# A change to a kernel

A Trainium2 kernel in raw Bass for eight cores. Each change is traced through the code before it is run; then its result is given, and at the end why.

## The inputs

From the reference program:

~~~python
D_MODEL = 1024
BATCH = 1
SEQ = 2048
DEPTH = 1
MIX_WIDTH = D_MODEL
HGRN_WIDTH = D_MODEL // 2
HGRN_EXPAND = 128
HGRN_HEADS = HGRN_WIDTH // HGRN_EXPAND
HGRN_DV = HGRN_WIDTH // HGRN_HEADS
HGRN_CHUNK = 64
FOX_WIDTH = MIX_WIDTH - HGRN_WIDTH
FOX_HEAD_DIM = 64
FOX_HEADS = FOX_WIDTH // FOX_HEAD_DIM
Q_BLOCK = 128
D_FF = 4 * D_MODEL
NORM_EPS = 1e-6
SPLIT_SIZES = (HGRN_WIDTH, HGRN_WIDTH, HGRN_WIDTH, HGRN_WIDTH,
               FOX_WIDTH, FOX_WIDTH, FOX_WIDTH, FOX_HEADS)
IN_COLS = sum(SPLIT_SIZES)
SPLIT_POINTS = tuple(int(v) for v in np.cumsum(SPLIT_SIZES)[:-1])
kernel_name = "hymba_hgrn2_fox_hybrid"
_drawn_inputs = setup_inputs
def setup_inputs(seed: int = 0) -> dict:
    key = jax.random.key(seed)
    ks = jax.random.split(key, 12)
    f32 = jnp.float32
    x = jax.random.normal(ks[0], (BATCH, SEQ, D_MODEL), f32)
    lower_bounds = 0.1 * jax.random.normal(ks[1], (DEPTH, HGRN_WIDTH), f32)
    norm1_w = 1.0 + 0.02 * jax.random.normal(ks[2], (DEPTH, D_MODEL), f32)
    w_in = jax.random.normal(ks[3], (DEPTH, D_MODEL, IN_COLS), f32) * D_MODEL ** -0.5
    fox_f_bias = jax.random.uniform(ks[4], (DEPTH, FOX_HEADS), f32, minval=0.0, maxval=3.0)
    q_norm_w = 1.0 + 0.02 * jax.random.normal(ks[5], (DEPTH, FOX_HEAD_DIM), f32)
    k_norm_w = 1.0 + 0.02 * jax.random.normal(ks[6], (DEPTH, FOX_HEAD_DIM), f32)
    hgrn_norm_w = 1.0 + 0.02 * jax.random.normal(ks[7], (DEPTH, HGRN_DV), f32)
    w_out = jax.random.normal(ks[8], (DEPTH, MIX_WIDTH, D_MODEL), f32) * MIX_WIDTH ** -0.5
    norm2_w = 1.0 + 0.02 * jax.random.normal(ks[9], (DEPTH, D_MODEL), f32)
    w_up = jax.random.normal(ks[10], (DEPTH, D_MODEL, D_FF), f32) * D_MODEL ** -0.5
    w_down = jax.random.normal(ks[11], (DEPTH, D_FF, D_MODEL), f32) * D_FF ** -0.5
    return {"x": x, "lower_bounds": lower_bounds, "norm1_w": norm1_w, "w_in": w_in,
            "fox_f_bias": fox_f_bias, "q_norm_w": q_norm_w, "k_norm_w": k_norm_w,
            "hgrn_norm_w": hgrn_norm_w, "w_out": w_out, "norm2_w": norm2_w,
            "w_up": w_up, "w_down": w_down}
def setup_inputs(seed=0):
    import zlib
    import numpy as np
    out = dict(_drawn_inputs(seed))
    spreads = {}
    factors = {'q_norm_w': 8.0, 'k_norm_w': 8.0, 'hgrn_norm_w': 6.681, 'norm2_w': 3.372}
    for name, (base, spread) in spreads.items():
        noise = np.random.default_rng([zlib.crc32(name.encode()), seed]).standard_normal(out[name].shape)
        drawn = base * np.exp(spread * noise) if base else spread * noise
        out[name] = __import__('jax').numpy.asarray(drawn.astype(out[name].dtype))
    for name, factor in factors.items():
        out[name] = (out[name] * factor).astype(out[name].dtype)
    return out
~~~

## The kernel

This version passes the check below. Parts that the changes do not touch are left out, as marked.

~~~python
from contextlib import ExitStack
import concourse.bass as bass
from concourse import mybir
F32 = mybir.dt.float32
F32R = mybir.dt.float32r
ALU = mybir.AluOpType
ACT = mybir.ActivationFunctionType
AX = mybir.AxisListType
CORES = 8
P = 128
BANK = 512
S = 2048
DM = 1024
DT = DM // P
TT = S // P
OWN = TT // CORES
EARLIER = TT - OWN
HH = 4
# ... lines 19 to 47 left out
LAST = TT - 2
JOBS = [(g, n) for g in (HQ, HG, FQ, HF0, FK, FV) for n in range(OWN)] + [(g, n) for n in range(OWN, LAST) for g in (FK, FV)]
JOBS += [(g, n) for g in (FK, FV) for n in range(LAST, TT)] + [(HI, n) for n in range(OWN)]
# ... lines 51 to 67 left out
ROWS = [(0, part) for part in range(PARTS)] + [(1, part) for part in range(PARTS // 2, PARTS)]
# ... lines 69 to 124 left out
        self.within, self.q_decayed = sb("within", [P, HH, OWN, P]), sb("q_decayed", [P, HH, OWN * P])
# ... lines 126 to 270 left out
class WithinOwn:
# ... lines 272 to 428 left out
    def pe_levels(self, pe, h, chunk):
        n, t = OWN * h + chunk, slice(chunk * P, (chunk + 1) * P)
        pe.wait_ge(self.ql_done, 8 * h + 8)
        pe.wait_ge(self.kl_done, 8 * h + 8)
        pe.wait_ge(self.masked_done, n)
        for lvl in range(LV):
            m = self.nc.tensor.matmul(self.level_ps[:, lvl, :], self.kl[:, lvl, t], self.ql[:, lvl, t], start=True, stop=True)
        m.then_inc(self.a_ready, 1)
# ... lines 437 to 449 left out
class HeadKeys:
# ... lines 451 to 454 left out
    def load_queries(self, sp, h):
        pair, dims = h // 2, slice(h % 2 * FD, (h % 2 + 1) * FD)
        src = self.q_in.rearrange("(part pair) p t -> pair p part t", part=2)[pair][dims]
        for half in range(2):
            sp.dma_start(self.q[half * FD:(half + 1) * FD].bitcast(F32), src).then_inc(self.q_loaded, 16)
    def load(self, sp, h, cols=slice(0, S)):
        pair, dims = h // 2, slice(h % 2 * FD, (h % 2 + 1) * FD)
        for part in range(2):
            sp.dma_start(self.kst[part * FD:(part + 1) * FD, cols].bitcast(F32),
                         self.k_in[part * FH // 2 + pair][dims, cols]).then_inc(self.kst_loaded, 16)
def first_pass(nc, c, ctx, block, tiles, arena, head_keys, inp, q_out, k_out, v_out, cum_out):
# ... lines 466 to 471 left out
    misc = c.banks[:, VALUE_BANKS[LAST][1]]
    within = WithinOwn(nc, c, ctx, arena, level_ps, small_ps, misc[:, LAST_AT:LAST_AT + HH * OWN], kdt,
                       arena.late("p_last", [P, HH, OWN]))
# ... lines 475 to 498 left out
    def turns_at(n):
        if n >= LAST:
            return (TURNS + n - 1,)
        return (TURNS + n - 2, TURNS + n - 1) if n % 2 else ()
    def part_of(n):
        h, part = divmod(n - OWN, 3)
        return (h, part) if h < HH else (None, None)
    @block.sync
    def _(sp):
# ... lines 508 to 544 left out
        for n in range(OWN, LAST):
# ... lines 546 to 551 left out
        store_turn(TURNS + LAST - 1)
# ... lines 553 to 559 left out
        store_turn(TURNS + LAST)
        tiles.load(sp, SECOND)
        load_group(sp, c, inp["weights"], HF, (2, 3))
        store_v(LAST)
# ... lines 564 to 569 left out
    def _(pool):
# ... lines 571 to 615 left out
        for n in range(OWN, TT):
            h, part = part_of(n)
            if part in (0, 1):
                within.pool_keys(pool, h, (within.FIRST, within.SECOND)[part])
# ... lines 620 to 623 left out
    def _(act):
# ... lines 625 to 690 left out
        for n in range(OWN, TT):
            h, part = part_of(n)
# ... lines 693 to 695 left out
            if part == 0:
                within.act_exponents(act, h, within.FIRST)
            elif part == 1:
# ... lines 699 to 705 left out
            if part == 2:
                within.act_key(act, h)
            if part == 2 and h + 1 < HH:
# ... lines 709 to 721 left out
    def _(dve):
# ... lines 723 to 862 left out
        for n in range(OWN, TT):
            h, part = part_of(n)
            if part == 0:
                within.dve_sums(dve, h)
            if part in (0, 1):
                within.dve_differences(dve, h, (within.FIRST, within.SECOND)[part])
# ... lines 869 to 872 left out
            if part in (0, 1):
                within.dve_queries(dve, h, (within.FIRST, within.SECOND)[part])
            done = (h, 0) if part == 2 else ((n - OWN) // 3 - 1, 1) if n >= OWN + 3 and (n - OWN) % 3 == 0 else None
            if done:
                within.dve_masked(dve, *done)
            if n == TT - 1:
                cut_lo(nc, dve, c, HI, (0, 1))
            norm_heads(FK, n)
            for r in turns_at(n):
                low_turn(r)
            if done:
                within.dve_within(dve, *done)
            if n < LAST:
                value(n)
        tiles.cut_lo(dve, TT)
        cut_lo(nc, dve, c, HI, (2, 3))
        value(LAST)
        low_turn(TURNS + TT - 1)
        value(TT - 1)
        gate_biased()
        tiles.cut_lo(dve, TT + 1)
        gate_sums()
        cut_lo(nc, dve, c, HF, (0,))
        inputs(0)
        cut_lo(nc, dve, c, HF, (1,))
        tiles.cut_lo(dve, SECOND)
        dve.wait_ge(gl_pe, 1)
        within.dve_last(dve)
        gate_padded()
        cut_lo(nc, dve, c, HF, (2,))
        inputs(1)
        cut_lo(nc, dve, c, HF, (3,))
        within.dve_states(dve)
    @block.tensor
    def _(pe):
        def job(g, n, ds=range(DT)):
            j = JOB[(g, n)]
            if ds[0] == 0 and LEFT[j] is not None:
                pe.wait_ge(c.acc_free, LEFT[j] + 1)
            if g == FV:
                m = tiles.product_halves(pe, c, [c.banks[:, bank, 0:cols.stop - cols.start] for bank, cols in zip(VALUE_BANKS[n], VALUE_COLS)],
                                         g, n, n == 0, ds)
            else:
                m = tiles.product(pe, c, acc[j], g, n + TT if g == HI else n, n == 0, ds)
            if ds[-1] == DT - 1:
                m.then_inc(c.acc_ready, 1)
        def turn(r):
            pe.wait_ge(normed_done, r + 1)
            if r >= 2:
                pe.wait_ge(turn_out, r - 1)
            for pair in range(PAIRS):
                at = slice(pair * P, (pair + 1) * P)
                m = nc.tensor.transpose(turn_ps[:, r % 2, at], normed[:, r % 2, at], c.ident[:])
            m.then_inc(turn_ready, 1)
        def gate_products():
            pe.wait_ge(gl_dve, 5)
            within.pe_last(pe)
            nc.tensor.matmul(misc[:, 0:P], later[:], gate[:].rearrange("p h n -> p (h n)"), start=True, stop=False)
            nc.tensor.matmul(misc[:, 0:P], c.ones[:], sums_ex[:].rearrange("p h n -> p (h n)"), start=False, stop=True).then_inc(gl_pe, 1)
        pe.wait_ge(c.pool_made, 4)
        for _ in range(WARMING):
            nc.tensor.matmul(turn_ps[:, 0, 0:P], c.ones[:], c.ones[:], start=True, stop=True)
        for g, k in PAIR_ORDER[:PAIRS * (FK + 1)]:
            for n in range(OWN):
                job(g, n, range(2 * k, 2 * k + 2))
            if (g, k) == (FQ, 2):
                pe.wait_ge(c.pool_made, 13)
                pe.wait_ge(c.acc_free, JOB[(HQ, 0)] + 1)
                within.turn_tokens(pe, 0)
            elif (g, k) == (HF0, 1):
                pe.wait_ge(c.acc_free, JOB[(HQ, 1)] + 1)
                within.turn_tokens(pe, 1)
            elif (g, k) == (HF0, PAIRS - 1):
                turn(0)
            elif (g, k) == (FK, 1):
                turn(1)
        pe.wait_ge(ff_ready, 1)
        job(FV, 0)
        job(FV, 1, range(DT // 2))
        turn(TURNS)
        pe.wait_ge(f_step, 2)
        within.turn_tokens(pe, OWN)
        job(FV, 1, range(DT // 2, DT))
        pe.wait_ge(f_step, 4)
        within.turn_tokens(pe, OWN + 1)
# ... lines 958 to 971 stand in the diff
            job(FK, n)
            turn(TURNS + n - 1)
        job(FV, LAST)
        pe.wait_ge(within.masked_done, OWN * HH)
        job(FV, TT - 1, range(DT // 2))
        turn(TURNS + TT - 1)
        job(FV, TT - 1, range(DT // 2, DT))
        job(HI, 0)
        job(HI, 1, range(DT // 2))
        gate_products()
        job(HI, 1, range(DT // 2, DT))
        pe.wait_ge(c.acc_free, len(JOBS) - 1)
        tiles.product(pe, c, c.banks[:, 0], HF, SECOND, True, range(DT // 4))
        pe.wait_ge(gl_dve, 6)
        nc.tensor.transpose(misc[:, P:2 * P], cb[:], c.ident[:]).then_inc(gl_pe, 1)
        tiles.product(pe, c, c.banks[:, 0], HF, SECOND, True, range(DT // 4, DT // 2))
        pe.wait_ge(c.acc_free, len(JOBS))
        within.pe_states(pe)
ST_RING = 3
STEPS = 2 * FH
MIXES = [[(t, d) for d in (4, 5, 6)] for t in (0, 1)] + [[(t, d) for d in range(4)] for t in (1, 0)] + [[(0, 7), (1, 7)]]
QUARTERS = [(t, k) for k in range(CW) for t in range(OWN)]
USES = [(kind, h, r) for h in range(FH - 1) for kind in ("score", "turn") for r in range(PIECES)]
USES += [("mix", 0, 0), ("score", FH - 1, 0), ("score", FH - 1, 1), ("mix", 0, 1)] + [("score", FH - 1, r) for r in range(2, PIECES)]
USES += [("turn", FH - 1, k) for k in range(PIECES)]
USES += [("mix", 0, j) for j in (2, 3, 4)] + [("quarter", 0, j) for j in range(len(QUARTERS))]
USE = {use: i for i, use in enumerate(USES)}
def second_pass(nc, c, ctx, block, tiles, arena, head_keys, inp, v_in, cum_in, out):
    def sb(name, shape, dt=F32, over=None, skip=0):
        return arena.put("a_" + name, shape, dt, over=over and "a_" + over, skip=skip)
    def sem(name):
        return ctx.enter_context(nc.semaphore("a_" + name))
    f, lnf = sb("f", [P, BANK]), sb("lnf", [P, BANK])
    key, v = sb("key", [P, 2, BANK]), sb("v", [P, 2, BANK])
    lnf_hi, lnf_lo = sb("lnf_hi", [P, 2, BANK], F32R), sb("lnf_lo", [P, 2, BANK], F32R)
    kd = sb("kd", [P, BANK])
    kst, q, kst_loaded, q_loaded = head_keys.kst, head_keys.q, head_keys.kst_loaded, head_keys.q_loaded
    v_raw, vcat = sb("v_raw", [P, TT, 2, FD]), sb("vcat", [P, TT, 2, FD], F32R)
    cb_own = sb("cb_own", [P, 1, BANK])
    cb = sb("cb", [P, 1, S])
    pt_hi, pt_lo = sb("pt_hi", [P, 2, BANK], F32R), sb("pt_lo", [P, 2, BANK], F32R)
    ot = sb("ot", [P, OWN * P])
    p = sb("p", [P, OWN * S])
    low = sb("low", [P, OWN, PARTS])
    total, recip = sb("total", [P, FH, OWN]), sb("recip", [P, FH, OWN])
    rec_ss, rec_rstd = sb("rec_ss", [P, OWN, HH]), sb("rec_rstd", [P, OWN, HH])
    ss, rstd_sq = sb("ss", [P, OWN, CW]), sb("rstd_sq", [P, OWN])
    first, between = sb("first", [1, 2, BANK], over="p", skip=4 * (ROW_AT[1] + S)), sb("between", [P, HH])
    x = arena.put("a_x", [P, OWN, DM], over="x_raw")
    mt_hi, mt_lo = (arena.put("a_mt_" + n, [P, OWN, DT, P], F32R, over="x_" + n) for n in ("hi", "lo"))
    u_hi, u_lo = (arena.put("a_u_" + n, [P, 2, HT, OWN * P], F32R, over="x_" + n) for n in ("hi", "lo"))
    y, yw = arena.put("a_y", [P, OWN, DM], over="kst"), sb("yw", [P, OWN, DM], over="vcat")
    w2, mix = sb("w2", [P, DM], over="v_raw"), sb("mix", [P, OWN, BANK], over="v_raw", skip=4 * DM)
    ht_hi, ht_lo = sb("ht_hi", [P, DT, OWN * P], F32R, over="key"), sb("ht_lo", [P, DT, OWN * P], F32R, over="lnf_hi")
    relu, junk = sb("relu", [P, 2, BANK], over="f"), sb("junk", [P, BANK], over="kd")
    c.w_hi.append(sb("w_hi2", [P, DT, BANK], F32R, over="p"))
    c.w_lo.append(sb("w_lo2", [P, DT, BANK], F32R, over="cb"))
    acc = [c.banks[:, k] for k in range(2)]
    o_ps, e_ps, state_ps = (c.banks[:, k] for k in range(2, 5))
    st = [c.banks[:, 5 + k] for k in range(ST_RING)]
    rec_ps = {1: e_ps, 0: state_ps}
    out_ps = {(0, 0): acc[0], (1, 0): acc[1], (1, 1): e_ps, (0, 1): state_ps}
    up_ps = [o_ps, *(st[USE[("quarter", 0, j)] % ST_RING] for j in (1, 2, 3))]
    sig_done, f_step, f_done, key_done, ln_done, lnf_hi_done, lnf_lo_done, e_ready, e_done, kd_done, state_done, v_done = (
        sem(n) for n in ("sig_done", "f_step", "f_done", "key_done", "ln_done", "lnf_hi_done", "lnf_lo_done", "e_ready",
                         "e_done", "kd_done", "state_done", "v_done"))
    (cb_loaded, own_loaded, sums_masked, v_loaded, v_hi, v_cut, s_ready, scored, p_ready, t_ready, t_hi, t_lo, pv_done, o_copied,
     fold_ready, folded, recip_done, fin) = (sem(n) for n in (
         "cb_loaded", "own_loaded", "sums_masked", "v_loaded", "v_hi", "v_cut", "s_ready", "scored", "p_ready", "t_ready",
         "t_hi", "t_lo", "pv_done", "o_copied", "fold_ready", "folded", "recip_done", "fin"))
    first_done, carried, total_ready, total_read, newer_read = (sem(n) for n in (
        "first_done", "carried", "total_ready", "total_read", "newer_read"))
    (s0_done, s1_done, rec_ready, rec_squared, rec_summed, rec_root, mixed, mt_ready, mt_hi_done, mt_lo_done, x_in, w2_in, added,
     weighed, squared, rstd_step, h_ready, ht_hi_done, ht_lo_done, relu_done, sq_done, u_hi_done, u_lo_done, down_last, out_ready,
     out_stored) = (sem(n) for n in (
         "s0_done", "s1_done", "rec_ready", "rec_squared", "rec_summed", "rec_root", "mixed", "mt_ready", "mt_hi_done", "mt_lo_done",
         "x_own_in", "w2_in", "added", "weighed", "squared", "rstd_step", "h_ready", "ht_hi_done", "ht_lo_done", "relu_done",
         "sq_done", "u_hi_done", "u_lo_done", "down_last", "out_ready", "out_stored"))
    def probabilities(qt, at, end):
        return p[:, ROW_AT[qt] + at:ROW_AT[qt] + end]
    def turn_blocks(k):
        if k < BOTH:
            return [(qt, BETWEEN + 1 + 2 * k + j) for j in range(2) for qt in range(OWN)]
        return [(0, HT * (k - BOTH) + j) for j in range(HT)]
# ... lines 1056 to 1307 left out
    def _(dve):
# ... lines 1309 to 1324 left out
        def score(h, *rs):
            for r in rs:
                qt, part = ROWS[r]
                at, end = part * BANK, (part + 1) * BANK
# ... lines 1329 to 1335 left out
                if r % PARTS:
                    dve.wait_ge(scored, PIECES * h + r)
                    start = low[:, qt, part - 1:part]
                dve.wait_ge(s_ready, PIECES * h + r + 1)
                nc.vector.tensor_tensor_reduce(out=probabilities(qt, at, end), in0=ring("score", h, r)[:],
                                               in1=cb_own[:, 0] if r == BOTH else cb[:, 0, at:end],
                                               scale=1.0, scalar=start, op0=ALU.add, op1=ALU.min,
                                               accum_out=low[:, qt, part:part + 1]).then_inc(scored, 1)
# ... lines 1344 to 1348 left out
        def finish(h):
# ... lines 1350 to 1352 left out
            two = o_ps[:, OWN * P:2 * OWN * P].rearrange("p (j part e) -> p j part e", part=2, e=FD)
# ... lines 1354 to 1515 left out
    def _(pe):
# ... lines 1517 to 1559 left out
        def scores(h, *rs):
            for r in rs:
                qt, part = ROWS[r]
                at, end = part * BANK, (part + 1) * BANK
# ... lines 1564 to 1580 left out
        def values(h, *ks):
            for k in ks:
# ... lines 1583 to 1587 left out
                if k < BOTH:
                    for j in range(2):
                        for part in (pt_hi, pt_lo):
                            m = nc.tensor.matmul(o_ps[:, 0:OWN * P], vcat[:, blocks[OWN * j][1]].rearrange("p two e -> p (two e)"),
                                                 part[:, k % 2, j * OWN * P:(j + 1) * OWN * P],
                                                 start=k == 0 and j == 0 and part is pt_hi, stop=False, skip_group_check=True)
                else:
                    for j, (_, key_tile) in enumerate(blocks):
                        for part, half in ((pt_hi, 0), (pt_lo, 0), (pt_hi, 1)):
                            m = nc.tensor.matmul(o_ps[0:FD, 0:P], vcat[:, key_tile, half, :], part[:, k % 2, j * P:(j + 1) * P],
# ... lines 1598 to 1859 left out
~~~

## The check

Each version is built for the chip and then run in the instruction-level simulator with its race detector on. The run must end, and the outputs must be finite and agree with the reference within bounds. A version can fail by a data race, a semaphore race, a deadlock, NaN or inf, wrong values, a read of memory that it has not written, or a refusal by the build. The simulator fills memory that was never written with NaN and refuses most reads of bytes that still belong to an earlier tile. The race detector takes semaphore waits and drains, with what follows from them, as order. Queue order serves between TensorE's matmuls and transposes, except in the row-tile case below; on another engine it does not order a compute instruction's write after an earlier compute instruction's read, whatever the distance. It also counts as data races, when nothing orders them, two engines on one PSUM bank and 32-partition quadrant, reads included; two matmuls from different row tiles of one tiling mode into one bank and quadrant; and two Pool instructions in which different Q7 cores both read or both write the same 16 partitions, the cores being counted from each operand's start partition. A wait on an engine's compute instruction covers its earlier compute instructions. Most reads of SBUF or PSUM bytes last written under another tensor's name are refused, padding included.

## Change 1, to the kernel above

~~~diff
--- before.py
+++ after.py
@@ -958,14 +958,14 @@
         for n in range(OWN, LAST):
             h, part = part_of(n)
             job(FK, n)
+            if part == 0 and h >= 1:
+                within.pe_levels(pe, h - 1, 1)
             for r in turns_at(n):
                 turn(r)
             if part == 2:
                 within.pe_levels(pe, h, 0)
                 within.pe_key(pe, h)
             job(FV, n)
-            if part == 2:
-                within.pe_levels(pe, h, 1)
         for n in range(LAST, TT):
             if n == TT - 1:
                 pe.wait_ge(within.kdt_done, HH)
~~~

### Trace

1. The diff has two touched places in the PE loop `for n in range(OWN, LAST)`.
 - Added after `job(FK, n)`: `if part == 0 and h >= 1: within.pe_levels(pe, h - 1, 1)`. It touches `level_ps`, `kl`, `ql` and the semaphores `ql_done`, `kl_done`, `masked_done`, `a_ready`.
 - Removed after `job(FV, n)`: `if part == 2: within.pe_levels(pe, h, 1)`, with the same buffers and semaphores.
 - The loop `for n in range(LAST, TT)` appears only as context.

2. Constants: S = 2048 and P = 128 give TT = 16; OWN = 16 // 8 = 2; LAST = 14; HH = 4. The PE loop runs n = 2 to 13. `part_of(n)` is `divmod(n - 2, 3)`: n=2 (0,0), 3 (0,1), 4 (0,2), 5 (1,0), 8 (2,0), 11 (3,0), 12 (3,1), 13 (3,2). For n=14 it is (4,2..) only after the division 12 // 3 = 4, part 0, and `h < HH` fails, so it returns (None, None).

3. Correction to step 2: `divmod(12, 3)` is (4, 0), and the returned pair is (None, None).

4. First trip of the moved call. Before the change, PE at n=4 issued levels (0,0), `pe_key`, `job(FV, 4)`, levels (0,1). Now (0,1) follows `job(FK, 5)`. Its waits are `ql_done` >= 8, `kl_done` >= 8 and `masked_done` >= 1. DVE issues `within.dve_masked(dve, 0, 0)` in its n=4 trip (`done = (h, 0) if part == 2`), so that wait can be met. The operands are the same `t = slice(128, 256)` slices.

5. Could DVE refill `ql` for head 1 before the later read? In its n=5 trip DVE calls `dve_queries(dve, 1, ...)` ahead of `dve_masked(0, 1)`. The body is left out, so its guard is not printed. In program order on PE, only `job(FK, 5)` now stands in front of the levels; its `acc_free` wait concerns a bank released by an earlier job, and the table `LEFT` is left out too. No printed line shows a cycle or an unguarded overwrite here.

6. Middle trip: n=8 issues (1,1), whose index is `n = OWN * h + chunk` = 3, waiting for `masked_done` >= 3. DVE at n=7 issues masked (1,0), the third one. That matches.

7. Last trips: n=11 issues (2,1), index 5, waiting for `masked_done` >= 5, met by DVE's (2,0) at n=10. At n=13, part is 2 and h is 3: levels (3,0), index 6, then `pe_key(3)`, then `job(FV, 13)`. Who issues levels (3,1), index 7? The added condition needs part 0 with h = 4, which would be n=14, and the loop stops at 13.

8. Does the tail supply it? The loop for n=14 and 15 holds the wait `pe.wait_ge(within.kdt_done, HH)`, `job(FK, n)` and `turn(TURNS + n - 1)`. After it come `job(FV, LAST)` and `pe.wait_ge(within.masked_done, OWN * HH)`. Neither calls `pe_levels`. The diff and the printed lines cover the PE code from the loop through to `pe_states`, and no (3,1) call is in it.

9. Count of `a_ready`, which `m.then_inc(self.a_ready, 1)` raises once per call: the old loop made 4 calls for chunk 0 and 4 for chunk 1, 8 in all. The new loop makes 4 for chunk 0 and 3 for chunk 1 (n = 5, 8, 11), 7 in all.

10. The consumer: DVE at n=14 has `(n - OWN) % 3 == 0` and `n >= OWN + 3`, so `done = (12 // 3 - 1, 1)` = (3, 1), and it calls `within.dve_masked(dve, 3, 1)`. The body is left out. It must read `level_ps` written by the eighth levels call, and the engines are ordered only by semaphores, so in the passing version it likely waits for the eighth `a_ready`. With 7 increments DVE stops there.

11. Consequence on PE: `masked_done` stays at 7 while PE waits for OWN * HH = 8 before `job(FV, 15)`. The DVE work behind masked (3,1) at n=14, `norm_heads(FK, 14)` and `low_turn`, also does not run, so `turn(TURNS + 13)` on PE waits for `normed_done` as well. Both engines stand still. Could wrong values arise instead? That would need `dve_masked` not to wait for its levels, which would leave the passing kernel unordered between PE and DVE on the same bank.

12. Space, shapes and operand legality are unchanged: no new buffer, and the same matmul form.

13. Weighing: the three moved calls for heads 0 to 2 have satisfiable `masked_done` counts. The call for head 3 chunk 1 vanished, on every schedule, leaving `a_ready` one short for DVE's last masking and `masked_done` one short for PE. The forecast is a hang, with the left-out body of `dve_masked` as the only unprinted link.

Verdict before the run: it deadlocks (chance of passing: 2 in 100).

### Result

The version deadlocked.

~~~text
DeadlockException: Deadlock detected!
simulate(): machine quiescent with 5 timeline(s) still parked — deadlock:
  Core 0: DVE is stuck at I-1806 (EventSemaphore, just before kernel.py:400): r_a_ready (Sem152) is 7 and must be >= 8. Everything found on this core that adds to it has run; PE I-3411 (Matmult, kernel.py:435) is the last in program order.
  Core 0: SP is stuck at I-271 (DMACopy, kernel.py:511): p_turn_out (Sem178) is 15 and must be >= 16. DVE I-1812 (TensorTensor, kernel.py:768) would add 1, but comes 4 instructions after I-1806, where DVE is stuck; 2 more instructions would add to it.
  Core 0: PE is stuck at I-3523 (EventSemaphore, just before kernel.py:925): p_normed_done (Sem175) is 16 and must be >= 17. DVE I-1810 (TensorTensor, kernel.py:763) would add 1, but comes 3 instructions after I-1806, where DVE is stuck; 1 more instruction would add to it.
  Core 0: PL is stuck at I-647 (EventSemaphore, just before kernel.py:600): p_head_sums (Sem173) is 17 and must be >= 18. DVE I-1822 (TensorReduce, kernel.py:758) would add 1, but comes 10 instructions after I-1806, where DVE is stuck.
  Core 0: ACT is stuck at I-1123 (EventSemaphore, just before kernel.py:638): p_turn_ready (Sem177) is 16 and must be >= 17. PE I-3527 (Matmult, kernel.py:925) would add 1, but comes 4 instructions after I-3523, where PE is stuck; 1 more instruction would add to it.
~~~

## Trying a fix

Steps 7 to 10 found it: DVE's I-1806 lacks the eighth `r_a_ready`. PE, stuck at I-3523 for `p_normed_done` 17, needs I-1810 behind it. The head-3, chunk-1 levels must therefore stand before the first tail turn; behind `job(FK, LAST)` keeps the moved order.

~~~diff
--- before.py
+++ after.py
@@ -971,4 +971,6 @@
                 pe.wait_ge(within.kdt_done, HH)
             job(FK, n)
+            if n == LAST:
+                within.pe_levels(pe, HH - 1, 1)
             turn(TURNS + n - 1)
         job(FV, LAST)
~~~

The eighth call has index 7, and DVE's masking of (3, 0) at n=13 supplies its count. It raises `a_ready` to 8 before PE waits for the turn, so masking of (3, 1) can proceed. The remaining risk is a left-out writer of `kl`, `ql` or the level bank that relied on `job(FK, LAST)` coming after these levels, or a race in a later pass. Such a guard is possible but less likely than a pass. Chance of passing: 88 in 100.

The patched version passed the check.

The run confirms that the eighth levels call ends the deadlock and that its place passes in the simulator; the patched version was not run on a chip. The patch cures the fault and keeps all of the change's order. "must therefore stand before the first tail turn" is false: the turns 0, 1 and `TURNS` imply TURNS = 2, so that turn needs `normed_done` 16, which was met. Only the turn at n = 15 needs 17.

## Why change 1 failed

The deciding rule comes from the code and the message: a wait for 8 cannot be met by 7 increments. Before the change, the call under `if part == 2` stood in the same trip as chunk 0 of its head, so the loop's last trip also covered head 3.

A chip would likely hang too (not run): the Trainium skill's page on debugging hangs names unsatisfiable semaphore waits as a cause.

The trace in hindsight. The forecast was right, by the right cause. Steps 7 to 9 decided it. Step 10 named the DVE stop, but its wait lies in left-out lines; the message confirms it.

Step 2, "For n=14 it is (4,2..)", is false: it is (4,0), as step 3 corrects.

Step 11, "PE waits for OWN * HH = 8 before `job(FV, 15)`", is false: PE is parked earlier, inside a `turn`, on `normed_done` >= 17. Its "`turn(TURNS + 13)` on PE waits for `normed_done` as well" is false too: with TURNS = 2 that is turn 15, whose count is met. The stop is turn 16 at n = 15.

Step 5's refill doubt was left on unprinted guards; the patched version's pass settles it for the simulator only.

To carry over. When a call is deferred to a later trip of a loop, list the (head, chunk) pairs it covers through the last trip, and compare the count of its increments with the consumer's final wait, above all where the consumer's loop runs further.
